# A change to a kernel

A Trainium2 kernel in raw Bass. Each change is traced through the code before it is run; then its result is given, and at the end why.

## The inputs

From the reference program:

~~~python
D_MODEL = 2048
BATCH = 1
SEQ = 512
DEPTH = 1
CHUNK = 64
CONV_WIDTH = D_MODEL
CONV_K = 3
SSM_WIDTH = D_MODEL // 2
SSM_GROUP = 16
SSM_GROUPS = SSM_WIDTH // SSM_GROUP
SSM_STATE = 64
DT_MIN = 0.001
DT_MAX = 0.1
RMS_EPS = 1e-6
_SIZES = (CONV_WIDTH, CONV_WIDTH, CONV_WIDTH, CONV_WIDTH,
          SSM_WIDTH, SSM_WIDTH,
          D_MODEL, D_MODEL)
N_IN = int(sum(_SIZES))
SPLITS = tuple(int(s) for s in np.cumsum(_SIZES)[:-1])
D_MIX = D_MODEL
WIDTH_A = D_MIX // 2
WIDTH_B = D_MIX - WIDTH_A
CHUNK_2 = 128
HEADS_A = 8
DH_A = WIDTH_A // HEADS_A
HEADS_B = 16
DH_B = WIDTH_B // HEADS_B
Q_BLOCK = 128
EPS = 1e-6
SPLIT_SIZES = (WIDTH_A, WIDTH_A, WIDTH_A, WIDTH_B, WIDTH_B, WIDTH_B, WIDTH_B, HEADS_B)
D_IN = sum(SPLIT_SIZES)
_drawn_inputs = setup_inputs
def setup_inputs(seed=0):
    out = dict(first_inputs(seed))
    for name, value in second_inputs(seed + 1).items():
        if name != "x":
            out[name + "_2"] = value
    return out
def setup_inputs(seed=0):
    import zlib
    import numpy as np
    out = dict(_drawn_inputs(seed))
    spreads = {}
    factors = {'norm_g': 5.152,
     'a_re': 64.0,
     'a_im': 64.0,
     'log_dt': 64.0,
     'b_re': 64.0,
     'b_im': 64.0,
     'c_re': 64.0,
     'c_im': 64.0,
     'b_glu': 200.0,
     'b_ada_2': 4.881,
     'ln_v_b_2': 8.0,
     'd_skip': 3.435,
     'w_glu': 4.84,
     'w_out_b': 2.993}
    for name, (base, spread) in spreads.items():
        noise = np.random.default_rng([zlib.crc32(name.encode()), seed]).standard_normal(out[name].shape)
        drawn = base * np.exp(spread * noise) if base else spread * noise
        out[name] = __import__('jax').numpy.asarray(drawn.astype(out[name].dtype))
    for name, factor in factors.items():
        out[name] = (out[name] * factor).astype(out[name].dtype)
    return out
~~~

## The kernel

This version passes the check below. Parts that the changes do not touch are left out, as marked.

~~~python
import numpy as np
import concourse.bass as bass
from concourse import mybir
F32 = mybir.dt.float32
F32R = mybir.dt.float32r
I32 = mybir.dt.int32
ALU = mybir.AluOpType
ACT = mybir.ActivationFunctionType
AX = mybir.AxisListType.X
EPS = 1e-6
KB = 1024
BASE = 16512
MAGIC = 12582912.0
NW = 3
NB = 3
AHEAD = 2
RING = 3
P0 = (0, 512, 896, 1152)
AB = (4, 5, 6, 7)
# ... lines 20 to 25 stand in the diff
    "xT", "w1", "wg", "wa", "wb", "wo", "w2", "wvv", "wf", "w3", "ada", "cols", "are", "aim", "ldt",
    "bstk", "cre", "cim", "wsT", "bsb",
]
# ... lines 29 to 41 stand in the diff
    "att_s": 4, "att_v": 16, "att_a": 4, "att_t": 4, "att_ca": 2, "att_cv": 2, "att_o": 1, "att_y": 1,
    "ug_a": 2, "ug_m": 1, "ug_p": 1, "ws": 16, "ws_p": 1, "con_pe": 1, "con_v": 1, "ln_v": 1, "ln_a": 1,
    "mix_pe": 1, "mix_v": 2, "y_a": 1, "y_v": 1, "x_v": 2, "x_a": 1, "x_p": 1,
    "n_pe": 1, "n_v": 1, "n_a": 1, "n_p": 1,
}
class Plan:
# ... lines 48 to 73 stand in the diff
            self.proj("wg", [t["wg"][m, 0]])
        for m in range(16):
            self.proj("wb", [t["wb"][m, 0]])
        for m in range(16):
            self.proj("wo", [t["wo"][m, c] for c in range(2)])
        for part in (2, 3):
            self.proj("seq", [t["wvv"][part, c] for c in range(8)])
        for j in range(8):
            for m in (24 + j, 32 + j, 48 + j):
                self.proj("qkg", [w2[m, c] for c in range(2)])
# ... lines 84 to 86 left out
        for part in (0, 1):
            self.proj("seq", [t["wvv"][part, c] for c in range(8)])
        for h in range(4, 8):
            for m in (h, 16 + h):
                self.proj("ug", [w2[m, c] for c in range(2)])
        for m in range(16):
            self.proj("w3", [t["w3"][m, c] for c in (1, 0)])
        self.n_units = len(self.item_of)
    def chunk(self, src):
# ... lines 96 to 101 stand in the diff
        self.ada_of[len(self.items)] = i
        self.item_of_ada.append(len(self.items))
        self.items.append(src)
        n = len(self.item_of) - AHEAD
        self.ada_at.setdefault(n, []).append(i)
        if i % 16 == 15:
            self.reduce_at[n + 4] = i // 16
    def proj(self, stage, srcs):
        self.projections.append((stage, [self.chunk(x) for x in srcs]))
    def stage(self, name):
        return [p for p, (stage, _) in enumerate(self.projections) if stage == name]
    def units(self, p):
        return self.projections[p][1]
    def last(self, p):
        return self.projections[p][1][-1]
def program(nc, t, out):
    plan = Plan(t)
    sem = {n: nc.alloc_semaphore("s_" + n) for n in SIGNALS}
    w_in = [nc.alloc_semaphore(f"w_in{i}") for i in range(NW)]
# ... lines 121 to 123 left out
    spilled = [nc.alloc_semaphore(f"spilled{i}") for i in range(2)]
    si_in = [nc.alloc_semaphore(f"si_in{i}") for i in range(2)]
    x1_out = [nc.alloc_semaphore(f"x1_out{i}") for i in range(2)]
    y_out = [nc.alloc_semaphore(f"y_out{i}") for i in range(4)]
    def nth(name, i, k=None):
        return sem[name], SIGNALS[name] * i + (SIGNALS[name] if k is None else k)
    def at(name, kb, shape, dt=F32):
# ... lines 131 to 137 stand in the diff
    mL = at("mL", 32, [128, 16, 512], F32R)
    X1 = at("X1", 0, [128, 16, 512])
    QA = at("QA", 0, [128, 2, 2, 512], F32R)
# ... lines 141 to 144 left out
    KBT = [[at(f"KB{i}{j}", kb, [128, 512], F32R) for j, kb in enumerate(kbs)]
           for i, kbs in enumerate(((26, 28), (30, 196)))]
    WS = at("WS", 0, [128, 8, 128])
# ... lines 148 to 153 left out
    AH, AL = at("AH", 64, [128, 16, 512], F32R), at("AL", 96, [128, 16, 512], F32R)
# ... lines 155 to 159 left out
    CB = at("CB", 64, [128, 2, 32, 32])
# ... lines 161 to 165 left out
    BRAW = at("BRAW", 92, [96, 2, 2, 128])
    BSTK = at("BSTK", 94, [96, 2, 2, 128], F32R)
    URAW = at("URAW", 96, [96, 2, 512])
# ... lines 169 to 175 stand in the diff
    U = at("U", 164, [128, 8, 512])
    VV = at("VV", 164, [128, 4, 1024])
    SO = at("SO", 180, [128, 2, 512])
    SI = at("SI", 184, [128, 2, 512])
    T = at("T", 188, [128, 4, 512])
    CV = at("CV", 196, [128, 514])
    EI = at("EI", 196, [16, 512], I32)
    ACC = at("ACC", 198.25, [128, 1024])
# ... lines 184 to 187 left out
    WFH, WFL = at("WFH", 33, [128, 16, 16], F32R), at("WFL", 34, [128, 16, 16], F32R)
    ncol = sum(n for _, n in COLS)
    PC = at("PC", 202.25, [128, ncol])
    ONE = at("ONE", 203.25, [128, 128])
    IDT = at("IDT", 203.75, [128, 128])
    CAU = at("CAU", 204.25, [128, 128])
    MOD = at("MOD", 204.75, [128, 48])
# ... lines 195 to 197 left out
    RSA = at("RSA", 205.75, [128, 512])
# ... lines 199 to 208 left out
    col, k0 = {}, 0
    for name, n in COLS:
        col[name] = PC[:, k0:k0 + n]
# ... lines 212 to 216 left out
    def PRq(q, k=None):
        o = 64 * q * (q + 1)
        return PR[:, o:o + 128 * (q + 1)] if k is None else PR[:, o + 128 * k:o + 128 * k + 128]
    def PTk(k):
        return PT[:, P0[k]:P0[k] + 512 - 128 * k]
    are, aim, ldt, dt, zr, zi, en, er, mag = (sm(i) for i in range(9))
# ... lines 223 to 237 stand in the diff
    for i, p in enumerate(spill_p):
        read[p] = [nth("sp_v", i)]
    for c in range(16):
        read[a_p[4 * c]] = [nth("a_a", c, 1)]
        read[a_p[4 * c + 1]] = [nth("a_v", c, 1)]
        read[a_p[4 * c + 2]] = [nth("a_v", c, 6)]
        read[a_p[4 * c + 3]] = [nth("a_v", c, 7)]
    for d in range(16):
        read[wa_p[d]] = [nth("ma", d)]
# ... lines 247 to 257 left out
    bank_of, bank_free, n, before = {}, {}, 0, [[], [], []]
    for p, (stage, _) in enumerate(plan.projections):
# ... lines 260 to 263 left out
        else:
            bank_of[p] = n % RING
            bank_free[p] = before[n % RING]
# ... lines 267 to 277 stand in the diff
            i = at_item[0]
            at_item[0] += 1
            if i >= len(plan.items):
                return
            if i - NW in plan.ada_of:
                e.wait_ge(sem["ada_v"], plan.ada_of[i - NW] + 1)
            elif i >= NW:
                e.wait_ge(*lo_done[plan.unit_of[i - NW]])
            e.dma_start(W[:, i % NW, :], plan.items[i]).then_inc(w_in[i % NW], 16)
        def unit():
            n = at_unit[0]
            at_unit[0] += 1
            if n + AHEAD < plan.n_units:
                while at_item[0] <= plan.item_of[n + AHEAD] + NW:
                    fetch()
            return n
        def load(src):
            i = loads[0] % 2
            loads[0] += 1
            e.dma_start(SI[:, i, :], src).then_inc(si_in[i], 16)
        def ssm():
# ... lines 299 to 304 left out
            def stack_load(j):
# ... lines 306 to 310 left out
                src = U[32 * (j % 4):32 * (j % 4) + 32, j // 4, :]
                for z in range(3):
                    e.dma_start(URAW[32 * z:32 * z + 32, s, :], src).then_inc(stk_u[s], 16)
# ... lines 314 to 318 left out
            stack_load(2)
            stack_load(3)
            for _ in range(4):
# ... lines 322 to 331 stand in the diff
            while done[0] < ssm_phases(n):
                next(beside, None)
                done[0] += 1
        e.dma_start(PC[:, :], t["cols"]).then_inc(sem["par"], 16)
        for i in range(8):
            if i in (0, 1, 4):
                fetch()
            e.dma_start(XS[:, 2 * i:2 * i + 2, :],
                        t["xT"][2 * i:2 * i + 2].rearrange("k p s -> p k s")).then_inc(x_in[i], 16)
# ... lines 341 to 364 stand in the diff
        for g in range(8):
            e.wait_ge(*(nth("g_v", g - 2, 2) if g >= 2 else nth("ma", 14 + g)))
            load(scratch["zb"][g])
            unit()
        for d in range(16):
            e.wait_ge(*(nth("b_v", d - 2, 1) if d >= 2 else nth("g_v", 6 + d, 2)))
            load(scratch["gb"][d])
            unit()
        for d in range(16):
            e.wait_ge(*(nth("o_v", d - 2, 1) if d >= 2 else nth("b_v", 14 + d, 1)))
# ... lines 375 to 377 left out
        e.wait_ge(sem["used"], plan.last(wo_p[-1]) + 1)
# ... lines 379 to 384 left out
        for _ in range(8):
# ... lines 386 to 400 left out
        for _ in range(16):
# ... lines 402 to 405 left out
        for _ in range(16):
            unit()
        for _ in range(16):
# ... lines 409 to 419 left out
                e.wait_ge(sem["n_v"], final_v[h, d2])
                if d in X2_POOL or d - 1 in X2_POOL:
                    e.wait_ge(sem["n_p"], final_p[h, d2])
# ... lines 423 to 426 left out
    def pe_program(e):
        at_unit = [0]
        def unit():
            n = at_unit[0]
            at_unit[0] += 1
            if n in plan.reduce_at:
                cb = plan.reduce_at[n]
                e.wait_ge(*nth("ada_v", cb))
                if cb > 0:
                    e.wait_ge(*nth("mod", cb - 1))
                else:
                    e.wait_ge(*nth("skip", 7))
                for q in range(8):
                    mm = e.matmul(bank[3][:, q:q + 1], ACC[:, 128 * q:128 * q + 128], ONE[:, 0:1],
                                  start=True, stop=True)
                mm.then_inc(sem["ada_pe"], 1)
            e.wait_ge(*lo_done[n])
            return n
# ... lines 445 to 448 left out
        def products(n, p, kc, k_first, k_last, XH, XL, ready=None):
            s, b = n % NB, bank_of[p]
            for k8 in range(8):
# ... lines 452 to 458 left out
                mm = triple(bank[b][:, :], WH[:, s, c], WL[:, s, c], XH(k), XL(k), k == k_first, k == k_last)
            mm.then_inc(sem["used"], 1)
        def project(p, XH, XL, ready=None, order=(0, 1), beside=None):
            for kc in order:
                n = unit()
                if beside is not None:
                    beside(n)
                products(n, p, kc, 8 * order[0], 8 * order[-1] + 7, XH, XL, ready)
        def token_sums(b, xs, qs=range(4)):
            for q in qs:
                for i, x in enumerate(xs):
                    mm = e.matmul(bank[b][:, q:q + 1], x[:, q4[q]], ONE[:, 0:1], start=i == 0, stop=i == len(xs) - 1)
            mm.then_inc(sem["sums"], 1)
        def spread(i, b, qs=range(4)):
            for q in qs:
                mm = e.matmul(bank[b][:, q4[q]], R4(i)[:, q:q + 1].to_broadcast([128, 128]), IDT[:, :],
                              start=True, stop=True)
            mm.then_inc(sem["spread"], 1)
        def ssm():
            for _ in range(PARAM_PHASES - 2):
                yield
            def drive(j):
                b, s = 4 + 2 * (j % 2), j % 2
                e.wait_ge(*nth("ssm_lu", j))
                e.wait_ge(*nth("ssm_lb", j))
                if j >= 2:
                    e.wait_ge(*nth("ssm_v", j - 2, 4))
# ... lines 486 to 512 stand in the diff
                next(beside, None)
                done[0] += 1
        def h_ready(k):
            e.wait_ge(*nth("xl", k))
        xh, xl = (lambda k: hH[:, k, :]), (lambda k: hL[:, k, :])
        for kc in range(2):
            for p in range(2):
                n = unit()
                products(n, u_p[p], kc, 0, 15, xh, xl, h_ready if p == 0 else None)
                if (kc, p) == (1, 0):
                    e.wait_ge(*nth("xacc", 15))
                    e.wait_ge(*nth("const", 4))
                    token_sums(3, [SO[:, 0, :]])
        e.wait_ge(sem["rms_v"], 6)
# ... lines 527 to 540 stand in the diff
            e.wait_ge(*nth("yb_v", k))
        for g, p in enumerate(wg_p):
            project(p, lambda k: ybH[:, k, :], lambda k: ybL[:, k, :], yb_ready if g == 0 else None, (0,))
        def b_ready(k):
            e.wait_ge(*nth("g_v", k))
        for d, p in enumerate(wb_p):
            project(p, lambda k: BH[:, k, :], lambda k: BL[:, k, :], b_ready if d == 0 else None, (0,))
        def m_ready(k):
            e.wait_ge(*nth("b_v", k))
# ... lines 550 to 559 left out
        def seq_project(i, beside=None):
            p = seq_p[i]
            for kc, n in enumerate(plan.units(p)):
# ... lines 563 to 566 left out
                for k2 in range(2):
# ... lines 568 to 571 left out
                    for q in range(4):
# ... lines 573 to 578 left out
                        mm = e.matmul(o, h2L[:, k, q4[q]], wh, start=False, stop=k == 15)
                        if k == 15 and q < 3:
                            mm.then_inc(sem["seq_q"], 1)
                mm.then_inc(sem["used"], 1)
        seq_project(0)
        e.wait_ge(sem["wfs_v"], 1)
        for k in range(16):
            mm = triple(fps, WFH[:, k, :], WFL[:, k, :], h2H[:, k, :], h2L[:, k, :], k == 0, k == 15)
        mm.then_inc(sem["fps"], 1)
        seq_project(1)
        def attention():
            for h in range(16):
# ... lines 591 to 606 left out
                for kt in range(4):
                    for q in range(kt, 4):
                        mm = e.transpose(bank[AB[kt]][:, q4[q]], PRq(q, kt), IDT[:, :])
# ... lines 610 to 614 left out
                for kt in range(4):
                    e.wait_ge(*nth("att_cv" if kt % 2 else "att_ca", h, kt // 2 + 1))
                    mm = e.matmul(o[:, 128 * kt:512], VV[:, kt, 64 * h:64 * h + 64], PTk(kt),
# ... lines 618 to 626 left out
        def constants():
            yield
            for h in range(8):
# ... lines 630 to 632 left out
                mm = e.matmul(bank[4 + h // 4][:, q4[h % 4]], ONE[:, :], WS[:, h, :], start=h % 4 == 0,
# ... lines 634 to 636 left out
        def mix(h):
# ... lines 638 to 642 left out
            for q in range(4):
                mm = e.matmul(bank[b][:, q4[q]], VV[:, q, 128 * h:128 * h + 128], WS[:, h, :],
                              start=q == 0, stop=q == 3, skip_group_check=True)
            mm.then_inc(sem["mix_pe"], 1)
        const = constants()
        seq_project(3, lambda n: next(const, None) if n % 4 == 0 else None)
        for _ in const:
# ... lines 650 to 659 left out
        units = [unit(), unit()]
        for h in range(2):
# ... lines 662 to 664 left out
            for i, (n, kc) in enumerate(zip(units, (1, 0))):
                for k8 in range(8):
# ... lines 667 to 674 left out
                    mm = triple(bank[b][:, half[h]], WH[:, n % NB, c], WL[:, n % NB, c],
# ... lines 676 to 681 left out
    def act_program(e):
        at_unit = [0]
        def hi(n):
# ... lines 685 to 687 left out
                e.wait_ge(sem["used"], n - NB + 1)
            e.activation(WH[:, n % NB, :], W[:, i % NW, :], ACT.Copy).then_inc(sem["hi"], 1)
        def unit():
            n = at_unit[0]
            at_unit[0] += 1
            if AHEAD < n + AHEAD + 1 <= plan.n_units and n > 0:
                hi(n + AHEAD)
            return n
        def projected(p):
            e.wait_ge(sem["used"], plan.last(p) + 1)
# ... lines 698 to 722 left out
        beside, done = ssm(), [0]
        def ssm_until(n):
            while done[0] < ssm_phases(n):
                next(beside, None)
                done[0] += 1
        e.wait_ge(*nth("const", 0))
        root_table()
        e.wait_ge(sem["par"], 16)
        for k in range(16):
# ... lines 732 to 735 left out
            e.activation(hH[:, k, :], XS[:, k, :], ACT.Identity, scale=col["g1"][:, k:k + 1]).then_inc(sem["xh"], 1)
# ... lines 737 to 739 left out
        e.activation(SC[:, :], col["c2"], ACT.Silu).then_inc(sem["silu_c"], 1)
# ... lines 741 to 743 left out
                root(0, 1)
        e.wait_ge(*nth("spread", 0))
        e.activation(RSA[:, :], bank[3][:, :], ACT.Copy).then_inc(sem["rsa"], 1)
# ... lines 747 to 765 stand in the diff
                        e.wait_ge(*nth("a_v", c - 1, 1))
# ... lines 767 to 776 stand in the diff
                for i in range(8):
                    e.activation(U[:, i, :], U[:, i, :], ACT.Gelu_apprx_tanh).then_inc(sem["yb_a"], 1)
                projected(a_p[-1])
            if 1 <= d <= 8:
                i = d - 1
                e.wait_ge(sem["yb_a"], i + 1)
                e.activation(ybH[:, i, :], U[:, i, :], ACT.Copy).then_inc(sem["yb_a"], 1)
            unit()
        for g, p in enumerate(wg_p):
            unit()
# ... lines 787 to 794 stand in the diff
            e.wait_ge(*nth("g_v", g, 2))
            e.activation(BH[:, g, :], o, ACT.Copy).then_inc(sem["g_a"], 1)
        for d, p in enumerate(wb_p):
            unit()
            e.wait_ge(*nth("b_v", d, 2))
            e.activation(mH[:, d, :], T[:, d % 2, :], ACT.Copy).then_inc(sem["b_a"], 1)
        for d, p in enumerate(wo_p):
# ... lines 802 to 810 left out
            e.activation(T[:, 3, :], x, ACT.Square, scale=col["fg"][:, d:d + 1]).then_inc(sem["o_a"], 1)
# ... lines 812 to 829 left out
        for kc in range(8):
# ... lines 831 to 841 left out
        for _ in range(8):
# ... lines 843 to 872 left out
        for j in range(8):
            buf = j % 2
            for i in range(3):
# ... lines 876 to 882 left out
                if i == 0:
                    if j >= 2:
                        e.wait_ge(*nth("att_s", 2 * (j - 2) + 1))
                    for hh in range(2):
                        src = b[rows[hh], :]
# ... lines 888 to 962 left out
            e.wait_ge(sem["n_v"], close_v[h])
# ... lines 964 to 969 left out
    def dve_program(e):
        at_unit = [0]
# ... lines 972 to 976 left out
        def lo(n):
            e.wait_ge(sem["hi"], n + 1)
            s = n % NB
            e.tensor_tensor(WL[:, s, :], W[:, plan.item_of[n] % NW, :], WH[:, s, :].bitcast(F32),
                            ALU.subtract).then_inc(sem["lo_v"], 1)
        def ada_chunk(i):
            item = plan.item_of_ada[i]
            w, c = W[:, item % NW, :], SC[:, i % 16:i % 16 + 1]
            e.wait_ge(w_in[item % NW], 16 * (item // NW + 1))
            if i == 0:
                e.wait_ge(*nth("silu_c", 0))
            if i % 16 == 0:
                if i > 0:
                    e.wait_ge(*nth("mod", i // 16 - 1))
                e.tensor_scalar(ACC[:, :], w, c, None, ALU.mult).then_inc(sem["ada_v"], 1)
            else:
                e.wait_ge(sem["ada_v"], i)
                e.scalar_tensor_tensor(out=ACC[:, :], in0=w, scalar=c, in1=ACC[:, :], op0=ALU.mult,
                                       op1=ALU.add).then_inc(sem["ada_v"], 1)
        def unit():
            n = at_unit[0]
            at_unit[0] += 1
# ... lines 999 to 1009 stand in the diff
            e.wait_ge(sem["used"], plan.last(p) + 1)
        def inv_rms(i, b, sums, root, qs=slice(0, 4), pre=None, times=None):
            r, v, y = R4(i)[:, qs], R4(4)[:, qs], R4(5)[:, qs]
            e.wait_ge(*nth("sums", sums))
            step("rms_v", e.tensor_scalar(v, bank[b][:, qs], 1.0 / 2048, EPS if pre is None else 0.0,
                                          ALU.mult, ALU.add))
            if pre is not None:
# ... lines 1017 to 1051 left out
        def ssm_params():
# ... lines 1053 to 1064 left out
            for i, bits in enumerate((7, 19, 30, 60)):
                part = float(np.floor(rest * 2.0 ** bits) / 2.0 ** bits) if i < 3 else float(rest)
# ... lines 1067 to 1155 left out
        def stack_low(j):
# ... lines 1157 to 1159 left out
            e.tensor_tensor(bl, BRAW[64:96, s, :, :], bl.bitcast(F32), ALU.subtract).then_inc(sem["ssm_lb"], 1)
        def ssm():
            phase = 0
            for _ in ssm_params():
                phase += 1
                if phase == PARAM_PHASES - 4:
                    stack_low(0)
                    stack_low(1)
                yield
# ... lines 1169 to 1182 stand in the diff
                if j > 0:
                    e.wait_ge(*nth("ssm_v", j - 1))
                e.tensor_tensor(v[0], c, br, ALU.mult).then_inc(sem["ssm_v"], 1)
                e.tensor_tensor(v[1], s, bi, ALU.mult).then_inc(sem["ssm_v"], 1)
                e.tensor_tensor(v[2], c, bi, ALU.mult).then_inc(sem["ssm_v"], 1)
                e.tensor_tensor(v[3], s, br, ALU.mult).then_inc(sem["ssm_v"], 1)
# ... lines 1189 to 1191 left out
                e.wait_ge(*nth("ssm_v", j, 2))
                e.tensor_tensor(v[0], v[0], v[1], ALU.add).then_inc(sem["ssm_v"], 1)
                e.wait_ge(*nth("ssm_v", j, 4))
                e.tensor_tensor(v[2], v[2], v[3], ALU.subtract).then_inc(sem["ssm_v"], 1)
                e.wait_ge(*nth("ssm_v", j, 5))
                e.tensor_tensor_scan(v[1], decay, v[0], 0.0, ALU.mult, ALU.add).then_inc(sem["ssm_v"], 1)
                yield
                e.wait_ge(*nth("ssm_v", j, 6))
                e.tensor_tensor_scan(v[3], decay, v[2], 0.0, ALU.mult, ALU.add).then_inc(sem["ssm_v"], 1)
                e.wait_ge(*nth("ssm_v", j, 7))
                e.tensor_tensor(v[0], c, v[1], ALU.mult).then_inc(sem["ssm_v"], 1)
# ... lines 1203 to 1210 stand in the diff
                e.tensor_tensor(v[0], s, v[1], ALU.mult).then_inc(sem["ssm_v"], 1)
                e.tensor_tensor(v[2], c, v[3], ALU.mult).then_inc(sem["ssm_v"], 1)
                e.wait_ge(*nth("ssm_v", j, 13))
                e.tensor_tensor(hi_, v[0], v[2], ALU.add).then_inc(sem["ssm_v"], 1)
# ... lines 1215 to 1220 stand in the diff
            while done[0] < ssm_phases(n):
                next(beside, None)
                done[0] += 1
        e.wait_ge(sem["par"], 16)
        for k in range(16):
            if k in (0, 2, 8):
                lo({0: 0, 2: 1, 8: 2}[k])
            e.wait_ge(*nth("xh", k))
            e.scalar_tensor_tensor(out=hL[:, k, :], in0=XS[:, k, :], scalar=col["g1"][:, k:k + 1],
                                   in1=hH[:, k, :].bitcast(F32), op0=ALU.mult,
                                   op1=ALU.subtract).then_inc(sem["xl"], 1)
# ... lines 1232 to 1236 left out
        for m, p in enumerate(u_p):
            if m >= 2:
                for _ in range(2):
# ... lines 1240 to 1254 stand in the diff
        cv = CV[:, 2:514]
        o = T[:, 1, :]
        for c in range(16):
# ... lines 1258 to 1265 stand in the diff
                    if c > 0:
                        e.wait_ge(*nth("a_v", c - 1, 5))
                    e.tensor_tensor(cv, bank[bank_of[p]][:, :], T[:, 0, :], ALU.mult).then_inc(sem["a_v"], 1)
                    e.wait_ge(*nth("a_v", c, 1))
# ... lines 1270 to 1277 stand in the diff
                        e.scalar_tensor_tensor(out=o, in0=CV[:, x:512 + x], scalar=taps[x], in1=o, op0=ALU.mult,
                                               op1=ALU.add).then_inc(sem["a_v"], 1)
                if i == 2:
                    projected(p)
                    e.wait_ge(*nth("a_v", c, 5))
                    e.tensor_tensor(o, o, bank[bank_of[p]][:, :], ALU.mult).then_inc(sem["a_v"], 1)
                if i == 3:
                    projected(p)
                    if c > 0:
                        e.wait_ge(*nth("a_v", c - 1, 8))
# ... lines 1288 to 1300 stand in the diff
                i = d - 1
                e.wait_ge(sem["yb_a"], 8 + i + 1)
                e.tensor_tensor(ybL[:, i, :], U[:, i, :], ybH[:, i, :].bitcast(F32),
                                ALU.subtract).then_inc(sem["yb_v"], 1)
            unit()
            projected(p)
            e.tensor_tensor(MA[:, d, :], bank[bank_of[p]][:, :], gate_in(at_load), ALU.mult).then_inc(sem["ma"], 1)
            at_load += 1
        for g, p in enumerate(wg_p):
            unit()
            o = T[:, g % 2, :]
            e.wait_ge(*nth("g_a", g, 1))
            e.tensor_tensor(o, o, U[:, g, :], ALU.mult).then_inc(sem["g_v"], 1)
            si = gate_in(at_load)
            at_load += 1
            e.wait_ge(*nth("g_v", g, 1))
            e.tensor_tensor(o, o, si, ALU.mult).then_inc(sem["g_v"], 1)
            e.wait_ge(*nth("g_a", g, 2))
            e.tensor_tensor(BL[:, g, :], o, BH[:, g, :].bitcast(F32), ALU.subtract).then_inc(sem["g_v"], 1)
        for d, p in enumerate(wb_p):
# ... lines 1321 to 1325 left out
            if d >= 2:
                e.wait_ge(*nth("b_v", d - 2))
            else:
                e.wait_ge(*nth("g_v", 6 + d))
            e.tensor_tensor(o, bank[bank_of[p]][:, :], si, ALU.mult).then_inc(sem["b_v"], 1)
            e.wait_ge(*nth("b_v", d, 1))
            e.tensor_tensor(o, o, MA[:, d, :], ALU.add).then_inc(sem["b_v"], 1)
            e.wait_ge(*nth("b_a", d))
            e.tensor_tensor(mL[:, d, :], o, mH[:, d, :].bitcast(F32), ALU.subtract).then_inc(sem["b_v"], 1)
        e.tensor_scalar(g2s, MOD[:, 16:32], 1.0, None, ALU.add).then_inc(sem["gm"], 1)
# ... lines 1336 to 1342 stand in the diff
            unit()
            x = X1[:, d, :]
            projected(p)
            si = gate_in(at_load)
            at_load += 1
            e.tensor_tensor(x, bank[bank_of[p]][:, :], si, ALU.add).then_inc(sem["o_v"], 1)
# ... lines 1349 to 1415 left out
        for kc in range(8):
# ... lines 1417 to 1427 left out
        for kc in range(8):
            unit()
            next(logf, None)
        for _ in logf:
# ... lines 1432 to 1506 left out
        for _ in range(8):
# ... lines 1508 to 1597 left out
                                       op1=ALU.mult).then_inc(sem["n_v"], 1)
# ... lines 1599 to 1601 left out
        for h in range(2):
            b = bank_of[w3_p[15]] if h == 0 else tail_bank
            e.wait_ge(*nth("n_pe", h))
            e.scalar_tensor_tensor(out=X2[:, 15, half[h]], in0=bank[b][:, half[h]], scalar=MOD[:, 47:48],
                                   in1=si[:, half[h]], op0=ALU.mult, op1=ALU.add).then_inc(sem["n_v"], 1)
# ... lines 1607 to 1613 left out
            else:
                for d2 in range(2, 5):
                    finish(0, d2)
                inv_rms(2, 5, 4, 4, slice(2, 4))
                for d2 in range(5, 8):
                    finish(0, d2)
                e.wait_ge(sem["n_a"], 4)
# ... lines 1621 to 1636 stand in the diff
                yield
            def stack_low(j):
                ul = USTK[0:32, j % 2, :]
                e.wait_ge(*nth("ssm_a", j, 1))
                e.tensor_tensor(ul, URAW[0:32, j % 2, :], ul.bitcast(F32), ALU.subtract).then_inc(sem["ssm_lu"], 1)
            def table(j, part):
                b = j % 2
                wr = W0[:, 0, j, :].unsqueeze(2).to_broadcast([128, 16, 32])
                wi = W0[:, 1, j, :].unsqueeze(2).to_broadcast([128, 16, 32])
# ... lines 1646 to 1656 stand in the diff
                e.tensor_tensor(o, o, y, ALU.add if part else ALU.subtract).then_inc(sem["ssm_p"], 1)
            stack_low(0)
            stack_low(1)
            for _ in range(4):
                yield
            e.wait_ge(sem["prm_v"], counts["param"])
# ... lines 1663 to 1676 left out
        beside, done = ssm(), [0]
        def ssm_until(n):
            while done[0] < ssm_phases(n):
                next(beside, None)
                done[0] += 1
        e.memset(ONE[:, :], 1.0).then_inc(sem["const"], 1)
        e.memset(IDT[:, :], 0.0).then_inc(sem["const"], 1)
        e.memset(CAU[:, :], 0.0).then_inc(sem["const"], 1)
        e.wait_ge(sem["const"], 2)
        e.affine_select(out=IDT[:, :], in_=IDT[:, :], compare_op=ALU.not_equal, fill=1.0, base=0,
                        pattern=[[-1, 128]], channel_multiplier=1).then_inc(sem["const"], 1)
        e.wait_ge(sem["const"], 3)
        e.affine_select(out=CAU[:, :], in_=CAU[:, :], compare_op=ALU.is_ge, fill=-1e30, base=0,
                        pattern=[[-1, 128]], channel_multiplier=1).then_inc(sem["const"], 1)
        for k in range(16):
            e.wait_ge(*nth("xsq", k))
            if k == 0:
                e.tensor_copy(SO[:, 0, :], T[:, 0, :]).then_inc(sem["xacc"], 1)
# ... lines 1695 to 1711 stand in the diff
            e.tensor_scalar(YK[:, d, :], X1[:, d, :], col["fg"][:, d:d + 1], g2s[:, d:d + 1], ALU.mult,
                            ALU.mult).then_inc(sem["o_p"], 1)
        e.wait_ge(*nth("rc", 0))
# ... lines 1715 to 1736 left out
                e.tensor_tensor(X2[:, d, half[h]], X2[:, d, half[h]], RF[h], ALU.mult).then_inc(sem["n_p"], 1)
                at_n += 1
                final_p[h, d // 2] = at_n
    counts, final_v, final_p, close_v = {}, {}, {}, {}
# ... lines 1741 to 1745 left out
def lay_out(i):
# ... lines 1747 to 1752 left out
    def col(v):
        return v.reshape(-1, 128).T
    w1 = i["w_in"][0]
# ... lines 1756 to 1799 left out
~~~

## The check

Each version is built for the chip and then run in the instruction-level simulator with its race detector on. The run must end, and the outputs must be finite and agree with the reference within bounds. A version can fail by a data race, a semaphore race, a deadlock, NaN or inf, wrong values, a read of memory that it has not written, or a refusal by the build. The simulator fills memory that was never written with NaN and refuses most reads of bytes that still belong to an earlier tile. The race detector takes semaphore waits and drains, with what follows from them, as order. Queue order serves between TensorE's matmuls and transposes, except in the row-tile case below; on another engine it does not order a compute instruction's write after an earlier compute instruction's read, whatever the distance. It also counts as data races, when nothing orders them, two engines on one PSUM bank and 32-partition quadrant, reads included; two matmuls from different row tiles of one tiling mode into one bank and quadrant; and two Pool instructions in which different Q7 cores both read or both write the same 16 partitions, the cores being counted from each operand's start partition. A wait on an engine's compute instruction covers its earlier compute instructions. Most reads of SBUF or PSUM bytes last written under another tensor's name are refused, padding included.

## Change 1, to the kernel above

~~~diff
--- before.py
+++ after.py
@@ -20,6 +20,10 @@
 SEQ_BANKS = (0, 1, 2, 7)
 X2_POOL = (3, 7, 11, 14)
 PARAM_PHASES = 21
+PARAM_UNITS = (4, 26)
+SSM_GATES = 13
+A_GATES = 16
+ADA_ORDER = (2, 3, 0, 1, 4, 5)
 SOFT = (2, 4, 8, 12)
 SCALED = (6, 10, 14, 16)
 PARAMS = [
@@ -29,13 +33,13 @@
 COLS = [("g1", 16), ("fg", 16), ("g2", 16), ("fg2", 16), ("cw", 48), ("bglu", 8), ("dsk", 8),
         ("bada", 48), ("c2", 16), ("lng", 8), ("lnb", 8), ("bf", 1)]
 SIGNALS = {
-    "par": 1, "const": 1, "hi": 1, "lo_v": 1, "lo_p": 1, "used": 1,
+    "par": 1, "const": 1, "hi": 1, "lo_v": 1, "used": 1,
     "xh": 1, "xl": 1, "xsq": 1, "xacc": 1, "silu_c": 1,
     "sums": 1, "rms_v": 1, "rms_a": 1, "spread": 1, "rsa": 1, "u_rd": 1,
     "prm": 16, "prm_v": 1, "cb0": 1, "ssm_v": 14, "ssm_p": 6, "ssm_a": 2, "ssm_lu": 1, "ssm_lb": 1,
     "ssm_bu": 1, "ssm_out": 1, "skip": 1,
     "sp_v": 1, "sp_a": 1, "ada_v": 16, "ada_pe": 1, "mod": 1, "rss": 1,
-    "a_v": 9, "a_a": 3, "a_p": 1, "yb_a": 1, "yb_v": 1, "ma": 1, "g_a": 2, "g_v": 3, "b_v": 3, "b_a": 1,
+    "a_v": 8, "a_a": 2, "a_p": 1, "al_a": 1, "al_v": 1, "yb_a": 1, "yb_v": 1, "ma": 1, "g_a": 2, "g_v": 3, "b_v": 3, "b_a": 1,
     "gm": 1, "o_v": 3, "o_a": 2, "o_p": 1, "rc": 1, "m_v": 1, "m_p": 1, "m_a": 1, "m_l": 1, "res": 1,
     "wf": 16, "wfs_a": 1, "wfs_v": 1, "fps": 1, "fg_v": 1, "seq_q": 3, "sv": 4,
     "q_fill": 1, "q_a": 8, "q_v": 6, "k_row": 64, "k_a": 4, "gate": 1,
@@ -48,26 +52,21 @@
     def __init__(self, t):
         self.items, self.item_of, self.unit_of, self.ada_of = [], [], {}, {}
         self.projections = []
-        self.ada_at, self.reduce_at, self.item_of_ada = {}, {}, []
+        self.ada, self.ada_at, self.reduce_at, self.item_of_ada = [], {}, {}, []
         w1, w2 = t["w1"], t["w2"]
         first = [self.chunk(w1[64 + m, c]) for c in range(2) for m in range(2)]
         self.projections += [("u", [first[0], first[2]]), ("u", [first[1], first[3]])]
         for m in range(2, 8):
             self.proj("u", [w1[64 + m, c] for c in range(2)])
+        for c in range(16):
+            for part in (0, 2, 1, 3):
+                self.proj("a", [w1[16 * part + c, kc] for kc in range(2)])
         for m in range(8):
             self.proj("zb", [w1[72 + m, c] for c in range(2)])
         for m in range(32):
+            if m == SSM_GATES + 1:
+                self.ada = [t["ada"][part, k] for part in ADA_ORDER for k in range(16)]
             self.proj("gate", [w1[80 + m, c] for c in range(2)])
-        n = 0
-        for c in range(16):
-            for part in (0, 2, 1, 3):
-                units = []
-                for kc in range(2):
-                    units.append(self.chunk(w1[16 * part + c, kc]))
-                    if n % 20 < 16 and n < 120:
-                        self.ada_chunk(t["ada"][n // 20, n % 20])
-                    n += 1
-                self.projections.append(("a", units))
         for m in range(16):
             self.proj("wa", [t["wa"][m, c] for c in range(2)])
         for m in range(8):
@@ -96,6 +95,8 @@
         self.unit_of[len(self.items)] = len(self.item_of)
         self.item_of.append(len(self.items))
         self.items.append(src)
+        if self.ada:
+            self.ada_chunk(self.ada.pop(0))
         return len(self.item_of) - 1
     def ada_chunk(self, src):
         i = len(self.ada_of)
@@ -131,7 +132,7 @@
         return nc.alloc_sbuf_tensor_at(name, shape, dt, offset=BASE + int(kb * KB))
     bank = [nc.alloc_psum_tensor(f"bank{i}", [128, 512], F32) for i in range(8)]
     scratch = {n: nc.dram_tensor("scr_" + n, [k, 128, 512], F32, kind="Internal").ap()
-               for n, k in (("zb", 8), ("ga", 16), ("gb", 16), ("x1", 16))}
+               for n, k in (("am", 16), ("zb", 8), ("ga", 16), ("gb", 16), ("x1", 16))}
     hH, hL = at("hH", 0, [128, 16, 512], F32R), at("hL", 32, [128, 16, 512], F32R)
     MA = at("MA", 0, [128, 16, 512])
     ybH, ybL = at("ybH", 32, [128, 8, 512], F32R), at("ybL", 48, [128, 8, 512], F32R)
@@ -169,7 +170,7 @@
     USTK = at("USTK", 100, [96, 2, 512], F32R)
     TAB = at("TAB", 104, [128, 2, 2, 512])
     V = at("V", 112, [128, 4, 512])
-    HH = at("HH", 120, [128, 2, 2, 512])
+    HH = [at(f"HH{i}", kb, [128, 2, 512]) for i, kb in enumerate((120, 124, 72, 198.25))]
     YK = at("YK", 64, [128, 16, 512])
     W = at("W", 128, [128, NW, 1024])
     WH, WL = at("WH", 140, [128, NB, 1024], F32R), at("WL", 152, [128, NB, 1024], F32R)
@@ -223,15 +224,7 @@
     u_p, zb_p, gate_p, a_p, wa_p, wg_p, wb_p, wo_p, seq_p, qkg_p, ug_p, w3_p = (
         plan.stage(s) for s in ("u", "zb", "gate", "a", "wa", "wg", "wb", "wo", "seq", "qkg", "ug", "w3"))
     spill_p = zb_p + gate_p
-    lo_on_pool = {n for p in spill_p for n in plan.units(p) if n % 2 == 0}
-    lo_done, n_v, n_p = [], 0, 0
-    for n in range(plan.n_units):
-        if n in lo_on_pool:
-            n_p += 1
-            lo_done.append((sem["lo_p"], n_p))
-        else:
-            n_v += 1
-            lo_done.append((sem["lo_v"], n_v))
+    lo_done = [(sem["lo_v"], n + 1) for n in range(plan.n_units)]
     read = {}
     for i, p in enumerate(u_p):
         read[p] = [nth("u_rd", i)]
@@ -267,11 +260,13 @@
             before[n % RING] = read[p]
             n += 1
     tail_bank = n % RING
-    tiles_from, tiles_to = plan.units(zb_p[0])[0], plan.last(gate_p[-1])
+    tiles_from, tiles_to = PARAM_UNITS[1], plan.last(gate_p[SSM_GATES - 1])
     def ssm_phases(n):
         if n < tiles_from:
-            return max(0, (n - 4) * PARAM_PHASES // (tiles_from - 4))
-        return PARAM_PHASES + (n - tiles_from + 1) * 128 // (tiles_to - tiles_from + 1)
+            return max(0, (n - PARAM_UNITS[0]) * PARAM_PHASES // (tiles_from - PARAM_UNITS[0]))
+        return PARAM_PHASES + (n - tiles_from + 1) * 130 // (tiles_to - tiles_from + 1)
+    def ada_part(cb):
+        return slice(8 * ADA_ORDER[cb], 8 * ADA_ORDER[cb] + 8)
     def sp_program(e):
         at_item, at_unit, loads = [0], [0], [0]
         def fetch():
@@ -322,10 +317,10 @@
                 yield
             for j in range(32):
                 yield
+                yield
+                yield
                 if j + 4 < 32:
                     stack_load(j + 4)
-                yield
-                yield
                 yield
         beside, done = ssm(), [0]
         def ssm_until(n):
@@ -341,24 +336,28 @@
         for p in u_p:
             for _ in range(2):
                 ssm_until(unit())
+        for c in range(16):
+            for _ in range(8):
+                ssm_until(unit())
+            e.wait_ge(*nth("a_v", c))
+            e.dma_start(scratch["am"][c], SO[:, c % 2, :]).then_inc(spilled[c % 2], 16)
         for s, p in enumerate(spill_p):
             for _ in range(2):
                 ssm_until(unit())
+            c = s - 8 - A_GATES + 1
+            if 0 <= c < 16:
+                if c < 2:
+                    e.wait_ge(spilled[c], 16 * 8)
+                else:
+                    e.wait_ge(*nth("al_v", c - 2))
+                load(scratch["am"][c])
             dst = scratch["zb"][s] if s < 8 else scratch["ga"][s - 8] if s < 24 else scratch["gb"][s - 24]
             e.wait_ge(*nth("sp_a", s))
             e.dma_start(dst, SO[:, s % 2, :]).then_inc(spilled[s % 2], 16)
-        for _ in beside:
-            pass
-        for p in a_p:
-            unit()
-            unit()
-        e.wait_ge(spilled[0], 16 * 20)
-        e.wait_ge(spilled[1], 16 * 20)
+        e.wait_ge(spilled[0], 16 * 28)
+        e.wait_ge(spilled[1], 16 * 28)
         for d in range(16):
-            if d == 1:
-                e.wait_ge(*nth("a_v", 15))
-            if d >= 2:
-                e.wait_ge(*nth("ma", d - 2))
+            e.wait_ge(*(nth("ma", d - 2) if d >= 2 else nth("al_v", 14 + d)))
             load(scratch["ga"][d])
             unit()
             unit()
@@ -486,27 +485,30 @@
                 for z in range(2):
                     mm = e.matmul(bank[b + z][:, :], BSTK[:, s, z, :], USTK[:, s, :], start=True, stop=True)
                 mm.then_inc(sem["ssm_bu"], 1)
-            def readout(j):
-                o = bank[3][32 * (j % 4):32 * (j % 4) + 32, :]
-                e.wait_ge(*nth("ssm_v", j))
+            def readout(ut):
+                e.wait_ge(*nth("ssm_v", 4 * ut + 3))
+                if ut >= 1:
+                    e.wait_ge(*nth("skip", ut - 1))
+                for z in range(2):
+                    for i in range(4):
+                        mm = e.matmul(bank[3][32 * i:32 * i + 32, :], CB[:, z, 4 * ut + i, :], HH[i][:, z, :],
+                                      start=z == 0, stop=z == 1, skip_group_check=True)
+                mm.then_inc(sem["ssm_out"], 1)
+            yield
+            e.wait_ge(sem["prm_v"], counts["param"])
+            drive(0)
+            yield
+            for j in range(32):
+                yield
                 if j >= 4 and j % 4 == 0:
-                    e.wait_ge(*nth("skip", j // 4 - 1))
-                e.matmul(o, CB[:, 0, j, :], HH[:, j % 2, 0, :], start=True, stop=False)
-                e.matmul(o, CB[:, 1, j, :], HH[:, j % 2, 1, :], start=False, stop=True).then_inc(sem["ssm_out"], 1)
-            drive(0)
-            yield
-            yield
-            e.wait_ge(sem["prm_v"], counts["param"])
-            for j in range(32):
+                    readout(j // 4 - 1)
+                yield
                 if j + 1 < 32:
                     drive(j + 1)
                 yield
                 yield
-                if j >= 1:
-                    readout(j - 1)
-                yield
-                yield
-            readout(31)
+            yield
+            readout(7)
         beside, done = ssm(), [0]
         def ssm_until(n):
             while done[0] < ssm_phases(n):
@@ -527,14 +529,10 @@
         spread(0, 3)
         for p in u_p[2:]:
             project(p, xh, xl, beside=ssm_until)
-        for p in spill_p:
+        for p in a_p + spill_p:
             project(p, xh, xl, beside=ssm_until)
-        for _ in beside:
-            pass
-        for p in a_p:
-            project(p, xh, xl)
         def a_ready(k):
-            e.wait_ge(*nth("a_v", k))
+            e.wait_ge(*nth("al_v", k))
         for d, p in enumerate(wa_p):
             project(p, lambda k: AH[:, k, :], lambda k: AL[:, k, :], a_ready if d == 0 else None)
         def yb_ready(k):
@@ -747,19 +745,11 @@
         for p in u_p[2:]:
             for _ in range(2):
                 ssm_until(unit())
-        for s, p in enumerate(spill_p):
-            for _ in range(2):
-                ssm_until(unit())
-            e.wait_ge(*nth("sp_v", s))
-            o = SO[:, s % 2, :]
-            e.activation(o, o, ACT.Silu if s < 8 else ACT.Sigmoid).then_inc(sem["sp_a"], 1)
-        for _ in beside:
-            pass
         for c in range(16):
             for i in range(4):
                 p = a_p[4 * c + i]
-                unit()
-                unit()
+                for _ in range(2):
+                    ssm_until(unit())
                 if i == 0:
                     projected(p)
                     if c > 0:
@@ -767,10 +757,18 @@
                     e.activation(T[:, 0, :], bank[bank_of[p]][:, :], ACT.Copy).then_inc(sem["a_a"], 1)
             e.wait_ge(*nth("a_v", c, 7))
             e.activation(T[:, 2, :], T[:, 2, :], ACT.Silu).then_inc(sem["a_a"], 1)
-            e.wait_ge(*nth("a_v", c, 8))
-            if c == 0:
-                e.wait_ge(*nth("skip", 7))
-            e.activation(AH[:, c, :], T[:, 1, :], ACT.Copy).then_inc(sem["a_a"], 1)
+        for s, p in enumerate(spill_p):
+            ssm_until(unit())
+            c = s - 8 - A_GATES
+            if c >= 0:
+                if c == 0:
+                    e.wait_ge(*nth("skip", 7))
+                e.wait_ge(si_in[c % 2], 16 * (c // 2 + 1))
+                e.activation(AH[:, c, :], SI[:, c % 2, :], ACT.Copy).then_inc(sem["al_a"], 1)
+            ssm_until(unit())
+            e.wait_ge(*nth("sp_v", s))
+            o = SO[:, s % 2, :]
+            e.activation(o, o, ACT.Silu if s < 8 else ACT.Sigmoid).then_inc(sem["sp_a"], 1)
         for d, p in enumerate(wa_p):
             unit()
             if d == 0:
@@ -787,8 +785,6 @@
             projected(p)
             if g >= 2:
                 e.wait_ge(*nth("g_v", g - 2))
-            else:
-                e.wait_ge(*nth("a_v", 15))
             o = T[:, g % 2, :]
             e.activation(o, bank[bank_of[p]][:, :], ACT.Sigmoid,
                          bias=col["bglu"][:, g:g + 1]).then_inc(sem["g_a"], 1)
@@ -999,11 +995,11 @@
             if n in plan.reduce_at:
                 cb = plan.reduce_at[n]
                 e.wait_ge(*nth("ada_pe", cb))
-                e.tensor_tensor(MOD[:, 8 * cb:8 * cb + 8], bank[3][:, 0:8], col["bada"][:, 8 * cb:8 * cb + 8],
+                e.tensor_tensor(MOD[:, ada_part(cb)], bank[3][:, 0:8], col["bada"][:, ada_part(cb)],
                                 ALU.add).then_inc(sem["mod"], 1)
             for i in plan.ada_at.get(n, ()):
                 ada_chunk(i)
-            if n > 0 and n + AHEAD < plan.n_units and n + AHEAD not in lo_on_pool:
+            if n > 0 and n + AHEAD < plan.n_units:
                 lo(n + AHEAD)
             return n
         def projected(p):
@@ -1169,14 +1165,14 @@
             assert phase == PARAM_PHASES, phase
             v = [V[:, i, :] for i in range(4)]
             def skip_term(ut):
-                e.wait_ge(*nth("ssm_out", 4 * ut + 3))
+                e.wait_ge(*nth("ssm_out", ut))
                 e.wait_ge(*nth("u_rd", ut))
                 e.scalar_tensor_tensor(out=U[:, ut, :], in0=U[:, ut, :], scalar=col["dsk"][:, ut:ut + 1],
                                        in1=bank[3][:, :], op0=ALU.mult, op1=ALU.add).then_inc(sem["skip"], 1)
             for j in range(32):
                 c, s = TAB[:, j % 2, 0, :], TAB[:, j % 2, 1, :]
                 br, bi = bank[4 + 2 * (j % 2)][:, :], bank[5 + 2 * (j % 2)][:, :]
-                hr, hi_ = HH[:, j % 2, 0, :], HH[:, j % 2, 1, :]
+                hr, hi_ = HH[j % 4][:, 0, :], HH[j % 4][:, 1, :]
                 decay = mag[:, j:j + 1].to_broadcast([128, 512])
                 e.wait_ge(*nth("ssm_p", j))
                 e.wait_ge(*nth("ssm_bu", j))
@@ -1203,8 +1199,8 @@
                 e.wait_ge(*nth("ssm_v", j, 8))
                 e.tensor_tensor(v[2], s, v[3], ALU.mult).then_inc(sem["ssm_v"], 1)
                 yield
-                if j >= 2:
-                    e.wait_ge(*nth("ssm_out", j - 2))
+                if j >= 4:
+                    e.wait_ge(*nth("ssm_out", j // 4 - 1))
                 e.wait_ge(*nth("ssm_v", j, 10))
                 e.tensor_tensor(hr, v[0], v[2], ALU.subtract).then_inc(sem["ssm_v"], 1)
                 e.wait_ge(*nth("ssm_v", j, 11))
@@ -1215,6 +1211,7 @@
                 if j >= 1 and j % 4 == 0:
                     skip_term(j // 4 - 1)
                 yield
+            yield
             skip_term(7)
         beside, done = ssm(), [0]
         def ssm_until(n):
@@ -1240,15 +1237,6 @@
                     ssm_until(unit())
             projected(p)
             e.tensor_tensor(U[:, m, :], bank[bank_of[p]][:, :], RSA[:, :], ALU.mult).then_inc(sem["u_rd"], 1)
-        for s, p in enumerate(spill_p):
-            for _ in range(2):
-                ssm_until(unit())
-            projected(p)
-            if s >= 2:
-                e.wait_ge(spilled[s % 2], 16 * (s // 2))
-            e.tensor_tensor(SO[:, s % 2, :], bank[bank_of[p]][:, :], RSA[:, :], ALU.mult).then_inc(sem["sp_v"], 1)
-        for _ in beside:
-            pass
         e.tensor_tensor(RSS, RSA[:, :], RSA[:, :], ALU.mult).then_inc(sem["rss"], 1)
         e.memset(CV[:, 0:2], 0.0).then_inc(sem["rss"], 1)
         e.wait_ge(sem["rss"], 2)
@@ -1258,8 +1246,8 @@
             taps = [col["cw"][:, 16 * i + c:16 * i + c + 1] for i in range(3)]
             for i in range(4):
                 p = a_p[4 * c + i]
-                unit()
-                unit()
+                for _ in range(2):
+                    ssm_until(unit())
                 if i == 1:
                     projected(p)
                     e.wait_ge(*nth("a_a", c, 1))
@@ -1270,8 +1258,7 @@
                     e.tensor_tensor(cv, cv, RSS, ALU.mult).then_inc(sem["a_v"], 1)
                     e.wait_ge(*nth("a_v", c, 2))
                     if c > 0:
-                        e.wait_ge(*nth("a_a", c - 1, 3))
-                        e.wait_ge(*nth("a_v", c - 1, 9))
+                        e.wait_ge(*nth("a_v", c - 1, 8))
                     e.tensor_scalar(o, CV[:, 0:512], taps[0], None, ALU.mult).then_inc(sem["a_v"], 1)
                     for x in (1, 2):
                         e.wait_ge(*nth("a_v", c, 2 + x))
@@ -1288,13 +1275,24 @@
                     e.tensor_tensor(T[:, 2, :], bank[bank_of[p]][:, :], RSA[:, :], ALU.mult).then_inc(sem["a_v"], 1)
                     e.wait_ge(*nth("a_p", c))
                     e.wait_ge(*nth("a_v", c, 6))
-                    e.tensor_tensor(o, o, T[:, 2, :], ALU.mult).then_inc(sem["a_v"], 1)
-                    e.wait_ge(*nth("a_a", c, 3))
-                    e.tensor_tensor(AL[:, c, :], o, AH[:, c, :].bitcast(F32), ALU.subtract).then_inc(sem["a_v"], 1)
+                    if c >= 2:
+                        e.wait_ge(spilled[c % 2], 16 * (c // 2))
+                    e.tensor_tensor(SO[:, c % 2, :], o, T[:, 2, :], ALU.mult).then_inc(sem["a_v"], 1)
+        for s, p in enumerate(spill_p):
+            for _ in range(2):
+                ssm_until(unit())
+            c = s - 8 - A_GATES
+            if c >= 0:
+                e.wait_ge(*nth("al_a", c))
+                e.tensor_tensor(AL[:, c, :], SI[:, c % 2, :], AH[:, c, :].bitcast(F32),
+                                ALU.subtract).then_inc(sem["al_v"], 1)
+            projected(p)
+            e.wait_ge(spilled[s % 2], 16 * (s // 2 + 8))
+            e.tensor_tensor(SO[:, s % 2, :], bank[bank_of[p]][:, :], RSA[:, :], ALU.mult).then_inc(sem["sp_v"], 1)
         def gate_in(i):
             e.wait_ge(si_in[i % 2], 16 * (i // 2 + 1))
             return SI[:, i % 2, :]
-        at_load = 0
+        at_load = 16
         for d, p in enumerate(wa_p):
             unit()
             if 1 <= d <= 8:
@@ -1336,7 +1334,7 @@
         e.wait_ge(sem["gm"], 1)
         e.tensor_tensor(g2s, g2s, col["g2"], ALU.mult).then_inc(sem["gm"], 1)
         for i in range(2):
-            e.wait_ge(spilled[i], 16 * 20)
+            e.wait_ge(spilled[i], 16 * 28)
         e.wait_ge(*nth("b_v", 15))
         for d, p in enumerate(wo_p):
             unit()
@@ -1621,16 +1619,6 @@
                 for d2 in range(8):
                     finish(1, d2)
     def pool_program(e):
-        at_unit = [0]
-        def unit():
-            n = at_unit[0]
-            at_unit[0] += 1
-            m = n + AHEAD
-            if m in lo_on_pool:
-                e.wait_ge(sem["hi"], m + 1)
-                e.tensor_tensor(WL[:, m % NB, :], W[:, plan.item_of[m] % NW, :], WH[:, m % NB, :].bitcast(F32),
-                                ALU.subtract).then_inc(sem["lo_p"], 1)
-            return n
         def ssm():
             e.memset(CB[:, :, :, :], 0.0).then_inc(sem["cb0"], 1)
             for _ in range(PARAM_PHASES - 4):
@@ -1646,11 +1634,11 @@
                 er_ = E0[:, 0, j:j + 1, :].to_broadcast([128, 16, 32])
                 ei = E0[:, 1, j:j + 1, :].to_broadcast([128, 16, 32])
                 o = TAB[:, b, part, :].rearrange("p (a i) -> p a i", i=32)
-                y = T[:, 2 + part, :].rearrange("p (a i) -> p a i", i=32)
+                y = T[:, 3, :].rearrange("p (a i) -> p a i", i=32)
                 if j >= 2 and part == 0:
                     e.wait_ge(*nth("ssm_v", j - 2, 13))
-                if j >= 1:
-                    e.wait_ge(*nth("ssm_p", j - 1, 3 * part + 3))
+                if j >= 1 or part == 1:
+                    e.wait_ge(*(nth("ssm_p", j, 3) if part else nth("ssm_p", j - 1)))
                 e.tensor_tensor(o, er_, wi if part else wr, ALU.mult).then_inc(sem["ssm_p"], 1)
                 e.tensor_tensor(y, ei, wr if part else wi, ALU.mult).then_inc(sem["ssm_p"], 1)
                 e.wait_ge(*nth("ssm_p", j, 3 * part + 2))
@@ -1695,17 +1683,17 @@
             else:
                 e.wait_ge(*nth("xacc", k - 1))
                 e.tensor_tensor(SO[:, 0, :], SO[:, 0, :], T[:, k % 4, :], ALU.add).then_inc(sem["xacc"], 1)
-        for _ in range(4):
-            unit()
-        for p in u_p[2:] + spill_p:
-            for _ in range(2):
-                ssm_until(unit())
-        for _ in beside:
-            pass
+        for n in range(4, plan.units(a_p[0])[0]):
+            ssm_until(n)
         for c in range(16):
+            for i in range(4):
+                for n in plan.units(a_p[4 * c + i]):
+                    ssm_until(n)
             e.wait_ge(*nth("a_a", c, 2))
             e.wait_ge(*nth("rsa", 0))
             e.tensor_tensor(T[:, 2, :], T[:, 2, :], RSA[:, :], ALU.mult).then_inc(sem["a_p"], 1)
+        for _ in beside:
+            pass
         e.wait_ge(sem["gm"], 2)
         for d in range(16):
             e.wait_ge(*nth("o_v", d, 1))
~~~

### Trace

1. Hunks, in order:
- New constants PARAM_UNITS, SSM_GATES, A_GATES, ADA_ORDER.
- SIGNALS: `lo_p` dropped, `a_v` 9→8, `a_a` 3→2, `al_a` and `al_v` added.
- Plan: stage "a" moves ahead of "zb". `self.ada` is filled at gate m=14 and popped inside `chunk`.
- DRAM scratch "am"; HH becomes four tensors at 120, 124, 72 and 198.25 KB.
- All low halves go to `lo_v`; new `ssm_phases` and `ada_part`.
- SP: stack loads move, am stores and loads are added, `spilled` totals become 28.
- PE: `readout` is per four tiles, `drive(0)` sits behind `prm_v`, and `a_ready` waits on `al_v`.
- ACT: AH is written in the spill loop from SI.
- DVE: skip waits, HH waits, SO for the a product, AL in the spill loop, `at_load = 16`, MOD by `ada_part`.
- Pool: `unit` removed, table scratch only T[3], loops reordered.

2. Phase counts. `ssm_phases` reaches 21+130=151 at the last unit of gate_p[12]. PE has 19 yields, then 2, then 4×32, then 1, which is 150; the 151st `next` runs `readout(7)`. SP's loop keeps four yields per tile. On DVE three yields per tile are printed; lines 1189 to 1191 are left out, and the old budget of 128 implies the fourth there. The extra `yield` puts `skip_term(7)` in call 151. The counts agree.

3. Readout. For j=4, PE runs `readout(0)`, waiting on `nth("ssm_v", 3)`, which is 56. DVE for j=4 writes HH[0] only after `nth("ssm_out", 0)`. For j=5 to 7 it waits on the same value, and for j=8 on `ssm_out` 2. `readout(1)` waits on skip 0, which DVE issues at the end of j=4. The eight matmuls write quadrants 0 to 3 of bank 3, each quadrant with start at z=0 and stop at z=1. The PSUM page clears written bits by bank and quadrant, so no group clears another. This is closed by the `skip` and `ssm_out` waits.

4. SO and spilled. For c=0 and 1 DVE writes SO[c]; for c=2 it waits on `spilled[0]` at 16, and for c=15 on `spilled[1]` at 112. The spill s=0 waits on 16*8=128, after all eight am stores of that slot; s=39 waits on 16*27. The totals are 8+20=28 per slot. Only one store per semaphore is in flight, since each refill of SO waits for the previous store. No fault here.

5. SI and AH/AL. SP loads am[0] at s=23 after `spilled[0]` reaches 128, and am[15] at s=38 after al_v 14. ACT reads slot c%2 at s=c+24 with `si_in` at 16*(c//2+1): c=0 at s=24 needs 16, c=15 at s=39 needs 128. The gate loads then follow with `at_load = 16`, so DVE expects 16*9 on slot 0, which is the ninth load. AH[0] waits for skip 7, and AL[0] follows al_a, so the earlier SSM users of 64 to 128 KB are covered. This holds.

6. Does HH3 at 198.25 collide with ACC at the same address? ACC is first written by `ada_chunk(0)`. Let N be the first unit of gate 14. `chunk` appends unit N, then `n = len(self.item_of) - AHEAD` gives N-1, the last unit of gate 13. `skip_term(7)` ran by the last unit of gate 12, after `ssm_out` 7. The reuse is ordered.

7. T: Pool's table now uses only T[3], while the a stage uses T[0] to T[2]. For part 1 `nth("ssm_p", j, 3)` guards the reuse of y, and for part 0 `nth("ssm_p", j - 1)` does. Whether the parameter phases (lines 1067 to 1155) use T, CV or SO is left out; they now overlap units 16 to 26. Lines 161 to 165, which place what lies at 72 KB, are also left out.

8. The ada schedule by hand. Old code: `if n % 20 < 16 and n < 120`, so sixteen chunks on consecutive units were followed by four units without any. New code pops one on every `chunk` call: `if self.ada: self.ada_chunk(self.ada.pop(0))`. Chunk i therefore stands at unit N-1+i, for i from 0 to 95, with no gap. The unchanged lines `if i % 16 == 15: self.reduce_at[n + 4] = i // 16` put group 0's reduction at N-1+15+4 = N+18. Chunk 16 stands at N+15.

9. Is chunk 16 free to run at N+15? DVE's `ada_chunk(16)` has i % 16 == 0 and i > 0, so it executes `e.wait_ge(*nth("mod", i // 16 - 1))`, that is mod >= 1. The only increment of `mod` is DVE's own, in `unit()`: `if n in plan.reduce_at:` followed by `.then_inc(sem["mod"], 1)`. For cb=0 that happens at n = N+18, three units later in the same DVE program. With the old gap, chunk 15 at unit u put the reduction at u+4 and chunk 16 at u+5, so the increment came first; now chunk 16 is at u+1.

10. Can anything else raise mod? The PE reduction raises `ada_pe`, also at its unit N+18, and no other printed instruction raises `mod`. Could DVE issue the later instruction past the wait? The architecture page gives each engine its own instruction stream and program counter, and the PSUM page gives VectorE a strict FIFO queue. The increment lies behind the wait, so DVE stops at unit N+15. PE next lacks the low half `lo(N+17)`, which stands after the ada loop in that DVE unit, and stops at unit N+17 in `e.wait_ge(*lo_done[n])`. ACT and SP follow on `used` and `lo_done`.

11. Remaining places. `ada_part` maps cb 0 and 1 to MOD columns 16 to 31, needed for g2s; the planned order would have these at N+18 and N+34, before the wo stage. They are never reached. `lo_done` with n+1 matches DVE's lo order. The dropped `lo_p` has no printed user left.

12. Weighing. Step 9 is a self-wait on one engine, certain on every schedule, at unit N+15 within the gate spills. The left-out parameter scratch leaves only a possible overlap earlier, and no printed line shows one. The forecast is a deadlock: DVE waits at ada chunk 16 for a `mod` increment that it would issue itself three units later.

Verdict before the run: it deadlocks (chance of passing: 3 in 100).

### Result

The version deadlocked.

~~~text
DeadlockException: Deadlock detected!
simulate(): machine quiescent with 44 timeline(s) still parked — deadlock:
  core 0 I-13507: parked on SemWait { wait: SyncWait { sync_type: semaphore, id: 103, ant_name: Some("s_lo_v"), wait_mode: sem_ge_imm, wait_value: Some(206), wait_reg: None }, receive_overhead_ns: 29 }
  core 0 I-13524
~~~

## Trying a fix

Step 9 found this fault. `wait_value: Some(206)` on `s_lo_v` is PE at unit 205, step 10's N+17 with N = 188; the message is cut. `mod` must rise by chunk 16's unit. `n + 1` does that for all groups and keeps the chunks gapless, unlike restored gaps.

~~~diff
--- before.py
+++ after.py
@@ -107,5 +107,5 @@
         self.ada_at.setdefault(n, []).append(i)
         if i % 16 == 15:
-            self.reduce_at[n + 4] = i // 16
+            self.reduce_at[n + 1] = i // 16
     def proj(self, stage, srcs):
         self.projections.append((stage, [self.chunk(x) for x in srcs]))
~~~

Chunk 15 at unit n completes `ada_v`; at n+1 PE reduces before its products, and DVE adds into MOD before chunk 16. PE reaches n+1 with low halves DVE issued by unit n-1. The reductions fall at 203, 219, 235, 251, 267 and 283, all earlier than before. The new risk is tighter coupling of DVE to PE; a hidden later fault in left-out consumers of MOD, ACC or bank 3 weighs more. Chance of passing: 81 in 100.

The patched version passed the check.

The pass bears out the forecast that the `mod` increment now precedes the next group's first chunk at every group boundary, and it shows no second fault in the simulator; the patched version was not run on a chip. The patch cures the self-wait and keeps the gapless chunks. It gives up three of the four units between a group's last chunk and its reduction.

## Why change 1 failed

The rule that decides the case comes from the code: a wait cannot be met by an increment that the same engine issues later in its own program. The original kernel has the same wait and the same `n + 4`, but its `n % 20 < 16` left four empty units per group, so the increment came first. A chip would hang too, since the skill pages give each engine its own instruction stream and VectorE a strict FIFO queue.

The trace in hindsight. Steps 8 and 9 decided it and hold. One sentence of step 10 is false, without effect on the verdict: ACT and SP do not follow on `used` and `lo_done`. By the printed waits ACT gets past `hi(205)`, which needs only `used` at 203, and stops at `e.wait_ge(*nth("sp_v", s))` for s = 29. SP stops in `fetch` on `ada_v` at 17, the count of chunk 16. Step 2 inferred DVE's fourth yield from the old budget because the lines are left out, and step 7 left open where the parameter scratch lies. The patched version's pass, with those lines unchanged, speaks for both in the simulator only.

To carry over. When work items are rescheduled, recompute where each group's last item, its reduction at a fixed offset and the next group's first item fall, and check that no wait on one engine comes before an increment by that same engine which the wait needs.
